# Rescheduling the output projection, row turns and router around the attention loop on TensorE, with matching tail reordering on ScalarE and VectorE

A Trainium2 kernel in raw Bass, reviewed for correctness before it was run.

## The reference

~~~python
import jax, jax.numpy as jnp
from jax import lax
import numpy as np
D_MODEL = 1024
BATCH = 1
SEQ = 1024
DEPTH = 1
DEC_BATCH = 1
DEC_SEQ = 32
PAST_LEN = 256
CHUNK = 64
HEAD_DIM = 64
A_HEADS = D_MODEL // (2 * HEAD_DIM)
A_KV_HEADS = max(1, A_HEADS // 4)
WINDOW = 128
A_PREV_CHUNKS = -(-WINDOW // CHUNK)
A_ROWS = A_PREV_CHUNKS * CHUNK
B_HEADS = D_MODEL // (2 * HEAD_DIM)
B_PREV_CHUNKS = 8
B_ROWS = B_PREV_CHUNKS * CHUNK
REL_CLIP = 128
ROT_DIM = HEAD_DIM // 4
ROPE_THETA = 500000.0
N_GROUPS = 4
EXPERTS_PER_GROUP = 8
TOP_K = 2
EXPERT_FF = D_MODEL // 4
RMS_EPS = 1e-6
MASK_VALUE = -1e30
A_Q = A_HEADS * HEAD_DIM
A_KV = A_KV_HEADS * HEAD_DIM
B_W = B_HEADS * HEAD_DIM
IN_SPLITS = (A_Q, A_Q + A_KV, A_Q + 2 * A_KV, A_Q + 2 * A_KV + B_W, A_Q + 2 * A_KV + 2 * B_W)
IN_WIDTH = A_Q + 2 * A_KV + 3 * B_W
MIX_WIDTH = A_Q + B_W
kernel_name = 'hymba_swa_sink_chunkband_hmoe_step'
def _rmsnorm(x, g):
    xf = x.astype(jnp.float32)
    y = xf * lax.rsqrt(jnp.mean(xf * xf, axis=-1, keepdims=True) + RMS_EPS)
    return (y * g.astype(jnp.float32)).astype(x.dtype)
def _partial_rope(x, pos):
    half = ROT_DIM // 2
    inv_freq = ROPE_THETA ** (-jnp.arange(half, dtype=jnp.float32) / half)
    ang = pos.astype(jnp.float32)[:, None] * inv_freq[None, :]
    cos = jnp.cos(ang)[None, :, None, :]
    sin = jnp.sin(ang)[None, :, None, :]
    xf = x.astype(jnp.float32)
    x1 = xf[..., :half]
    x2 = xf[..., half:ROT_DIM]
    out = jnp.concatenate([x1 * cos - x2 * sin, x2 * cos + x1 * sin, xf[..., ROT_DIM:]], axis=-1)
    return out.astype(x.dtype)
def _attend(q, k, v, q_pos, k_pos, n_prev, sinks, rel_bias):
    n, lq, h, d = q.shape
    hk = k.shape[2]
    g = h // hk
    qg = q.reshape(n, lq, hk, g, d)
    s = jnp.einsum('nqjgd,nsjd->njgqs', qg, k, preferred_element_type=jnp.float32) * (d ** -0.5)
    qc = (q_pos // CHUNK)[:, None]
    kc = (k_pos // CHUNK)[None, :]
    valid = (k_pos[None, :] >= 0) & (kc <= qc) & (kc >= qc - n_prev)
    if rel_bias is not None:
        idx = jnp.clip(k_pos[None, :] - q_pos[:, None], -REL_CLIP, REL_CLIP) + REL_CLIP
        s = s + rel_bias[:, idx].astype(jnp.float32).reshape(hk, g, lq, -1)
    s = jnp.where(valid, s, MASK_VALUE)
    if sinks is not None:
        sk = sinks.astype(jnp.float32).reshape(hk, g, 1, 1)
        m = jnp.maximum(jnp.max(s, axis=-1, keepdims=True), sk)
        e = jnp.exp(s - m)
        p = e / (jnp.sum(e, axis=-1, keepdims=True) + jnp.exp(sk - m))
    else:
        p = jax.nn.softmax(s, axis=-1)
    o = jnp.einsum('njgqs,nsjd->nqjgd', p, v.astype(jnp.float32))
    return o.reshape(n, lq, h, d).astype(q.dtype)
def _chunk_band_attention(q, k, v, n_prev, sinks, rel_bias):
    n, s, h, d = q.shape
    pad = n_prev * CHUNK
    band = pad + CHUNK
    kp = jnp.pad(k, ((0, 0), (pad, 0), (0, 0), (0, 0)))
    vp = jnp.pad(v, ((0, 0), (pad, 0), (0, 0), (0, 0)))
    def one_chunk(c):
        start = c * CHUNK
        qc = lax.dynamic_slice_in_dim(q, start, CHUNK, axis=1)
        kc = lax.dynamic_slice_in_dim(kp, start, band, axis=1)
        vc = lax.dynamic_slice_in_dim(vp, start, band, axis=1)
        q_pos = start + jnp.arange(CHUNK)
        k_pos = start - pad + jnp.arange(band)
        return _attend(qc, kc, vc, q_pos, k_pos, n_prev, sinks, rel_bias)
    out = lax.map(one_chunk, jnp.arange(s // CHUNK))
    return jnp.moveaxis(out, 0, 1).reshape(n, s, h, d)
def _project(x, pos, norm1, w_in, q_norm_a, k_norm_a, q_norm_b, k_norm_b):
    n, l, _ = x.shape
    hx = _rmsnorm(x, norm1)
    z = jnp.einsum('nld,de->nle', hx, w_in)
    qa, ka, va, qb, kb, vb = jnp.split(z, IN_SPLITS, axis=-1)
    qa = qa.reshape(n, l, A_HEADS, HEAD_DIM)
    ka = ka.reshape(n, l, A_KV_HEADS, HEAD_DIM)
    va = va.reshape(n, l, A_KV_HEADS, HEAD_DIM)
    qb = qb.reshape(n, l, B_HEADS, HEAD_DIM)
    kb = kb.reshape(n, l, B_HEADS, HEAD_DIM)
    vb = vb.reshape(n, l, B_HEADS, HEAD_DIM)
    qa = _partial_rope(_rmsnorm(qa, q_norm_a), pos)
    ka = _partial_rope(_rmsnorm(ka, k_norm_a), pos)
    qb = _rmsnorm(qb, q_norm_b)
    kb = _rmsnorm(kb, k_norm_b)
    return qa, ka, va, qb, kb, vb
def _hier_moe(x, w_rg, b_rg, w_re, b_re, w_gate, w_up, w_down):
    n, l, dm = x.shape
    t = x.reshape(n * l, dm)
    g_logits = jnp.einsum('td,dg->tg', t, w_rg, preferred_element_type=jnp.float32) + b_rg.astype(jnp.float32)
    g_prob = jax.nn.softmax(g_logits, axis=-1)
    g_top_p, g_top = lax.top_k(g_prob, 1)
    e_logits = jnp.einsum('td,gde->tge', t, w_re, preferred_element_type=jnp.float32) + b_re.astype(jnp.float32)
    e_sel = jnp.take_along_axis(e_logits, g_top[:, :, None], axis=1)[:, 0]
    e_top_v, e_top = lax.top_k(e_sel, TOP_K)
    e_w = jax.nn.softmax(e_top_v, axis=-1) * g_top_p
    gate_in_group = jnp.einsum('tk,tke->te', e_w, jax.nn.one_hot(e_top, EXPERTS_PER_GROUP, dtype=jnp.float32))
    gate = jax.nn.one_hot(g_top[:, 0], N_GROUPS, dtype=jnp.float32)[:, :, None] * gate_in_group[:, None, :]
    out = jnp.zeros((n * l, dm), jnp.float32)
    for gi in range(N_GROUPS):
        for ei in range(EXPERTS_PER_GROUP):
            a = t @ w_gate[gi, ei]
            b = t @ w_up[gi, ei]
            hdn = jax.nn.silu(a) * b * gate[:, gi, ei, None].astype(t.dtype)
            out = out + jnp.matmul(hdn, w_down[gi, ei], preferred_element_type=jnp.float32)
    return out.astype(x.dtype).reshape(n, l, dm)
def _merge(x, oa, ob, out_norm_a, out_norm_b, w_out, norm2, w_rg, b_rg, w_re, b_re, w_gate, w_up, w_down):
    n, l, _ = x.shape
    oa = _rmsnorm(oa.reshape(n, l, A_Q), out_norm_a)
    ob = _rmsnorm(ob.reshape(n, l, B_W), out_norm_b)
    x = x + jnp.einsum('nle,ed->nld', jnp.concatenate([oa, ob], axis=-1), w_out)
    return x + _hier_moe(_rmsnorm(x, norm2), w_rg, b_rg, w_re, b_re, w_gate, w_up, w_down)
def _layer_prompt(x, proj, attn, post):
    _, s, _ = x.shape
    pos = jnp.arange(s)
    qa, ka, va, qb, kb, vb = _project(x, pos, *proj)
    sinks, rel_bias = attn
    oa = _chunk_band_attention(qa, ka, va, A_PREV_CHUNKS, sinks, None)
    ob = _chunk_band_attention(qb, kb, vb, B_PREV_CHUNKS, None, rel_bias)
    y = _merge(x, oa, ob, *post)
    return y, (ka[:, -A_ROWS:], va[:, -A_ROWS:], kb[:, -B_ROWS:], vb[:, -B_ROWS:])
def _layer_sample(x, ca_k, ca_v, cb_k, cb_v, proj, attn, post):
    _, l, _ = x.shape
    q_pos = PAST_LEN + jnp.arange(l)
    qa, ka, va, qb, kb, vb = _project(x, q_pos, *proj)
    sinks, rel_bias = attn
    wa = ca_k.shape[1]
    wb = cb_k.shape[1]
    oa = _attend(qa, jnp.concatenate([ca_k, ka], axis=1), jnp.concatenate([ca_v, va], axis=1),
                 q_pos, PAST_LEN - wa + jnp.arange(wa + l), A_PREV_CHUNKS, sinks, None)
    ob = _attend(qb, jnp.concatenate([cb_k, kb], axis=1), jnp.concatenate([cb_v, vb], axis=1),
                 q_pos, PAST_LEN - wb + jnp.arange(wb + l), B_PREV_CHUNKS, None, rel_bias)
    y = _merge(x, oa, ob, *post)
    return y, (ka, va, kb, vb)
def setup_inputs(seed: int = 0) -> dict:
    key = jax.random.key(seed)
    ks = jax.random.split(key, 26)
    f32 = jnp.float32
    def nrm(k, shape, scale=1.0):
        return jax.random.normal(k, shape, f32) * scale
    a_rows = min(A_ROWS, PAST_LEN)
    b_rows = min(B_ROWS, PAST_LEN)
    return {
        'x_prompt': nrm(ks[0], (BATCH, SEQ, D_MODEL)),
        'x_sample': nrm(ks[1], (DEC_BATCH, DEC_SEQ, D_MODEL)),
        'cache_a_k': nrm(ks[2], (DEPTH, DEC_BATCH, a_rows, A_KV_HEADS, HEAD_DIM)),
        'cache_a_v': nrm(ks[3], (DEPTH, DEC_BATCH, a_rows, A_KV_HEADS, HEAD_DIM)),
        'cache_b_k': nrm(ks[4], (DEPTH, DEC_BATCH, b_rows, B_HEADS, HEAD_DIM)),
        'cache_b_v': nrm(ks[5], (DEPTH, DEC_BATCH, b_rows, B_HEADS, HEAD_DIM)),
        'norm1': 1.0 + nrm(ks[6], (DEPTH, D_MODEL), 0.02),
        'w_in': nrm(ks[7], (DEPTH, D_MODEL, IN_WIDTH), D_MODEL ** -0.5),
        'q_norm_a': 1.0 + nrm(ks[8], (DEPTH, HEAD_DIM), 0.02),
        'k_norm_a': 1.0 + nrm(ks[9], (DEPTH, HEAD_DIM), 0.02),
        'q_norm_b': 1.0 + nrm(ks[10], (DEPTH, HEAD_DIM), 0.02),
        'k_norm_b': 1.0 + nrm(ks[11], (DEPTH, HEAD_DIM), 0.02),
        'sinks_a': nrm(ks[12], (DEPTH, A_HEADS), 1.0),
        'rel_bias_b': nrm(ks[13], (DEPTH, B_HEADS, 2 * REL_CLIP + 1), 0.5),
        'out_norm_a': 1.0 + nrm(ks[14], (DEPTH, A_Q), 0.02),
        'out_norm_b': 1.0 + nrm(ks[15], (DEPTH, B_W), 0.02),
        'w_out': nrm(ks[16], (DEPTH, MIX_WIDTH, D_MODEL), MIX_WIDTH ** -0.5),
        'norm2': 1.0 + nrm(ks[17], (DEPTH, D_MODEL), 0.02),
        'w_router_group': nrm(ks[18], (DEPTH, D_MODEL, N_GROUPS), D_MODEL ** -0.5),
        'b_router_group': nrm(ks[19], (DEPTH, N_GROUPS), 0.01),
        'w_router_expert': nrm(ks[20], (DEPTH, N_GROUPS, D_MODEL, EXPERTS_PER_GROUP), D_MODEL ** -0.5),
        'b_router_expert': nrm(ks[21], (DEPTH, N_GROUPS, EXPERTS_PER_GROUP), 0.01),
        'w_gate': nrm(ks[22], (DEPTH, N_GROUPS, EXPERTS_PER_GROUP, D_MODEL, EXPERT_FF), D_MODEL ** -0.5),
        'w_up': nrm(ks[23], (DEPTH, N_GROUPS, EXPERTS_PER_GROUP, D_MODEL, EXPERT_FF), D_MODEL ** -0.5),
        'w_down': nrm(ks[24], (DEPTH, N_GROUPS, EXPERTS_PER_GROUP, EXPERT_FF, D_MODEL), EXPERT_FF ** -0.5),
    }
def reference(x_prompt, x_sample, cache_a_k, cache_a_v, cache_b_k, cache_b_v,
              norm1, w_in, q_norm_a, k_norm_a, q_norm_b, k_norm_b, sinks_a, rel_bias_b,
              out_norm_a, out_norm_b, w_out, norm2, w_router_group, b_router_group,
              w_router_expert, b_router_expert, w_gate, w_up, w_down):
    y_p = x_prompt
    y_s = x_sample
    ak_p, av_p, bk_p, bv_p = [], [], [], []
    ak_s, av_s, bk_s, bv_s = [], [], [], []
    for layer in range(DEPTH):
        proj = (norm1[layer], w_in[layer], q_norm_a[layer], k_norm_a[layer], q_norm_b[layer], k_norm_b[layer])
        attn = (sinks_a[layer], rel_bias_b[layer])
        post = (out_norm_a[layer], out_norm_b[layer], w_out[layer], norm2[layer],
                w_router_group[layer], b_router_group[layer], w_router_expert[layer], b_router_expert[layer],
                w_gate[layer], w_up[layer], w_down[layer])
        y_p, st_p = _layer_prompt(y_p, proj, attn, post)
        y_s, st_s = _layer_sample(y_s, cache_a_k[layer], cache_a_v[layer], cache_b_k[layer], cache_b_v[layer],
                                  proj, attn, post)
        ak_p.append(st_p[0]); av_p.append(st_p[1]); bk_p.append(st_p[2]); bv_p.append(st_p[3])
        ak_s.append(st_s[0]); av_s.append(st_s[1]); bk_s.append(st_s[2]); bv_s.append(st_s[3])
    a_k_prompt = jnp.stack(ak_p, axis=0)
    a_v_prompt = jnp.stack(av_p, axis=0)
    b_k_prompt = jnp.stack(bk_p, axis=0)
    b_v_prompt = jnp.stack(bv_p, axis=0)
    a_k_sample = jnp.stack(ak_s, axis=0)
    a_v_sample = jnp.stack(av_s, axis=0)
    b_k_sample = jnp.stack(bk_s, axis=0)
    b_v_sample = jnp.stack(bv_s, axis=0)
    return (y_p, y_s, a_k_prompt, a_v_prompt, b_k_prompt, b_v_prompt,
            a_k_sample, a_v_sample, b_k_sample, b_v_sample)
_drawn_inputs = setup_inputs
def setup_inputs(seed=0):
    import zlib
    import numpy as np
    out = dict(_drawn_inputs(seed))
    spreads = {}
    factors = {'q_norm_a': 4.107,
     'q_norm_b': 8.88,
     'k_norm_b': 7.623,
     'sinks_a': 8.0,
     'out_norm_a': 10.653,
     'b_router_group': 28.294,
     'b_router_expert': 20.542,
     'out_norm_b': 8.0,
     'norm2': 4.264}
    for name, (base, spread) in spreads.items():
        noise = np.random.default_rng([zlib.crc32(name.encode()), seed]).standard_normal(out[name].shape)
        drawn = base * np.exp(spread * noise) if base else spread * noise
        out[name] = __import__('jax').numpy.asarray(drawn.astype(out[name].dtype))
    for name, factor in factors.items():
        out[name] = (out[name] * factor).astype(out[name].dtype)
    return out
~~~

## The kernel before

This version passed the check below.

Parts that the change does not touch are left out, as marked.

~~~python
import numpy as np
import concourse.bass as bass
from concourse import mybir
from contextlib import ExitStack
F32 = mybir.dt.float32
BF16 = mybir.dt.bfloat16
I32 = mybir.dt.int32
ALU = mybir.AluOpType
ACT = mybir.ActivationFunctionType
AXX = mybir.AxisListType.X
D = 1024
P = 128
KD = D // P
SEQ, DEC = 1024, 32
NT = SEQ // P + 1
ROWS = NT * P
HD = 64
HEADS = 8
CACHE_A, CACHE_B = 128, 256
EPS = 1e-6
ARENA = 53200
NG, NE, FF = 4, 32, 256
NR = NG + NE
UNIT = 32
CAP = 3 * UNIT
NSTEP = NE * CAP // P
NOVER = 24
RING = 6
KW = 5 * P
EW = 2 * KD * FF + 2 * D
W_PART = ((0, KD * FF), (KD * FF, 2 * KD * FF), (2 * KD * FF, EW))
FAR = 1 << 20
BIG = 1e30
CHUNK = (512, 256, 512, 512, 512)
Z_BANK = (0, 1, 2, 3, 1)
CHUNK_AT = (0, 4096, 6144, 10240, 14336)
TILE = (0, 1, 2, 3, 4, 5, 6, 8, 7)
PLACE = (0, 1, 2, 3, 4, 5, 6, 8, 7)
SAMPLE, LAST = NT - 2, NT - 1
EARLY = NT - 2
# ... lines 41 to 67 left out
def build(nc, d, o):
    ctx = ExitStack()
    with ctx:
        def sem(name):
            return ctx.enter_context(nc.semaphore(name))
        arena = ctx.enter_context(nc.sbuf_tensor("arena", [P, ARENA], F32))
        ps = ctx.enter_context(nc.psum_tensor("ps", [P, 8 * 512], F32))
        top = [0]
        def place(n, at=None):
            a = top[0] if at is None else at
            if at is None:
                top[0] += n
            assert a + n <= ARENA, (a, n)
# ... lines 81 to 88 left out
        rbias = place(NR)
        logits = place(NT * NR).rearrange("p (t c) -> p t c", c=NR)
        sum_a = logits.rearrange("p t c -> p (t c)")[:, 0:P]
        ssx, rsx = place(2), place(2)
        eps = place(1)
# ... lines 94 to 112 left out
        KC = ROWS + CACHE_B
        ktb = place(4 * KC).rearrange("p (g c) -> p g c", g=4)
        KCA = ROWS + CACHE_A
# ... lines 116 to 178 left out
        top[0] = xc_at + D
        in_row = place(2 * EARLY * P).rearrange("p (n c) -> p n c", n=2 * EARLY)
        assert top[0] <= g_at + D
        top[0] = h2_at + D
        in_block = place(2 * EARLY * 2 * NSTEP).rearrange("p (n a c) -> p n a c", n=2 * EARLY, a=2)
        assert top[0] <= h2_at + 2 * D
        hot_block = junk[:, 0:2 * EARLY * NSTEP].rearrange("p (n c) -> p n c", n=2 * EARLY)
        top[0] = out_from + EW
        cntv = place(NE)
# ... lines 188 to 211 left out
        PT_BANK = (4, 5)
# ... lines 213 to 216 left out
        h2d = nc.dram_tensor("h2_rows", [ROWS, D], F32).ap()
# ... lines 218 to 291 left out
        s_oslot = sem("overflow_tables_ready")
        s_x2o = sem("residual_stored")
        s_w = [[sem(f"expert{j}_{part}_loaded") for part in ("half0", "half1", "down")] for j in range(RING)]
        s_g = [sem(f"rows_gathered{j}") for j in range(3)]
# ... lines 296 to 306 left out
        s_add = [sem(f"expert_out_added{j}") for j in range(2)]
        v_w = sem("overflow_expert_loaded")
        v_gi = sem("overflow_indices_copied")
        v_g = sem("overflow_rows_gathered")
        v_bx = sem("overflow_rows_transposed")
        v_xa = sem("overflow_rows_t_copied_by_act")
        v_xv = sem("overflow_rows_t_copied_by_dve")
        v_gu = sem("overflow_gate_up_made")
        v_sil = sem("overflow_silu_ready")
        v_h = sem("overflow_hidden_ready")
        v_ht = sem("overflow_hidden_transposed")
        v_hta = sem("overflow_hidden_t_copied")
        v_y = sem("overflow_out_made")
        v_ya = sem("overflow_out_copied_by_act")
        v_yv = sem("overflow_out_copied_by_dve")
        v_add = sem("overflow_out_added")
        v_done = sem("overflow_blocks_done")
        v_left = sem("overflow_loop_left")
        s_kv = sem("states_stored")
        s_dve = sem("dve_own")
        s_act = sem("act_own")
        s_pool = sem("pool_own")
        C_TR = 5
        units = [(t, m, 2 * p + r) for t in range(NT) for p in range(4) for m in (0, 1) for r in range(2)]
        NU = len(units)
        NV = NU // 2
        def unit_info(u):
            t, m, h = units[u]
            segs = tile_keys(TILE[t])[m]
            tiles, c = [], 0
            for col, n in segs:
                for k in range(0, n, P):
                    tiles.append((c + k, (col + k) // P, min(P, n - k)))
                c += n
            return t, m, h, segs, tiles, c
        def stat_at(m, h):
            return h // 4 * 8 + m * 4 + h % 4
        FIRST_OUT = 14
        HALVES = ({12: 1, 13: 1, 14: 1, 15: 2, 16: 1, 17: 1, 18: 1}, {20: 1, 21: 1, 22: 1, 23: 2, 24: 1, 25: 1, 26: 1})
        HALVES_6 = ({12: 1, 13: 2, 14: 1, 15: 2, 16: 1, 17: 1}, {19: 1, 20: 1, 21: 2, 22: 1, 23: 2, 24: 1})
        def when(t):
            if t == SAMPLE:
                return dict(adds=(12, 14), squares=15, norm=16, turn=9, router=21, logits=None)
            if t == SAMPLE - 1:
                return dict(adds=(17, 24), squares=25, norm=26, turn=14, router=31, logits=33)
            if t == SAMPLE - 2:
                return dict(adds=(18, 26), squares=27, norm=28, turn=15, router=34, logits=41)
            return dict(adds=(18, 26), squares=27, norm=28, turn=15, router=35, logits=43)
        def weights_of(t, g):
            for n, at in enumerate(HALVES_6 if t == SAMPLE - 1 else HALVES):
                n0 = 0
                for s, count in at.items():
                    if s == g:
                        return n, n0, n0 + count
                    n0 += count
            return None
        def turn_of(v):
            for t in range(LAST):
                i = v - 8 * (t + 1)
                if i in (4, 5):
                    return 0, t, i - 4
                if i - when(t)["turn"] in (0, 1):
                    return 1, t, i - when(t)["turn"]
            return None
        def pt_of(u):
            _, m, h = units[u]
            return (pt_a, pt_b)[m][:, h % 2]
        def first_bias(t, m):
            t = TILE[t]
            if t == NT - 1:
                return 0 if m == 0 else 2 * P
            return ((1 - min(t, 1)) if m == 0 else (4 - min(t, 4))) * P
        def pieces(do, u):
            for t in (u // 16 - 3, u // 16 - 2, u // 16 - 1):
                if 0 <= t < LAST:
                    do(t, u - 16 * (t + 1))
        block = ctx.enter_context(nc.Block())
        @block.sync
        def _(sp_):
            def load_x(t, j):
                sp_.dma_start(xt[:, j], d["xT"][t]).then_inc(s_xt[j], 16)
                sp_.dma_start(xr[:, j], d["x"][t]).then_inc(s_xr[j], 16)
            half = KD * CHUNK[0] // 2
            sp_.dma_start(xt[:, 0], d["xT"][0]).then_inc(s_xt[0], 16)
            sp_.dma_start(w_in[:, 0:half], d["w_in"][:, 0:half]).then_inc(s_win[0], 16)
            sp_.dma_start(xr[:, 0], d["x"][0]).then_inc(s_xr[0], 16)
            sp_.wait_ge(s_win0b, 16)
            with sp_.Fori(0, 4) as i:
                for j in range(2):
                    t = i * 2 + j
                    sp_.wait_ge(s_z, i * 10 + (5 * j + 1))
                    sp_.wait_ge(s_ssx, i * 10 + (5 * j + 1))
                    load_x(t + 1, 1 - j)
            sp_.wait_ge(s_z, 1 + 5 * (NT - 1) + 2)
            sp_.dma_start(bm, d["bias"]).then_inc(s_bload, 16)
            sp_.wait_ge(s_z, 1 + 5 * NT)
            sp_.wait_ge(s_ssx, 1 + 5 * NT)
            sp_.wait_ge(s_zn, NT)
            sp_.wait_ge(s_tr, C_TR + 4 * NT)
            sp_.dma_start(g_o, d["g_o"].partition_broadcast(P)).then_inc(s_cload, 16)
# ... lines 407 to 421 left out
            def store_rows(t):
                sp_.wait_ge(s_x2, 2 * (t + 1))
                sp_.dma_start(o["y"][TILE[t] * P:(TILE[t] + 1) * P, :], row[:, t]).then_inc(s_x2o, 16)
                sp_.wait_ge(s_h2, t + 1)
                sp_.dma_start(h2d[TILE[t] * P:(TILE[t] + 1) * P, :], h2[:, t % 2]).then_inc(s_h2o[t % 2], 16)
# ... lines 427 to 431 left out
            def load_expert(e):
                if e >= RING:
                    sp_.wait_ge(s_y, 2 * (last_step(e - RING) + 1))
                for part, (c0, c1) in enumerate(W_PART):
                    sp_.dma_start(ring[e % RING][:, c0:c1], d["wexp"][e, :, c0:c1]).then_inc(s_w[e % RING][part], 16)
            for t in range(NT):
# ... lines 438 to 442 left out
                if t == 6:
                    sp_.wait_ge(s_x2o, 16 * 6)
                    load_expert(0)
            sp_.wait_ge(s_ob, NU // 2)
# ... lines 447 to 463 left out
        def _(pool):
# ... lines 465 to 508 left out
            gather(3)
            pool.wait_ge(s_x2o, 16 * NT)
            for s in range(NSTEP):
                if s + 4 < NSTEP:
# ... lines 513 to 548 left out
        def _(act):
# ... lines 550 to 587 left out
            def chunks_out(t5, t4, t1, tt, j):
# ... lines 589 to 591 left out
                vat = va[:, tt, :] if isinstance(tt, int) else va[:, bass.ds(tt, 1), :].rearrange("p a c -> p (a c)")
                for c, dst in enumerate((z[:, j, 0:512], None, z[:, j, 640:1152], z[:, j, 1152:1664], vbt)):
                    if isinstance(tt, int) and tt == NT - 1:
                        for n in ((0, 1) if c == 0 else (c + 1,)):
# ... lines 596 to 686 left out
            def act_pieces(t, g):
                if t == SAMPLE and g in (11, 13):
                    n = (g - 11) // 2
                    for q in range(4):
                        act.wait_ge(s_pq[q], n + 1)
                    nc.scalar.activation(junk[:, 512 * n:512 * n + 512], bank(6), ACT.Copy).then_inc(s_ppa, 1)
                if g == when(t)["squares"]:
                    act.wait_ge(s_x2, 2 * (t + 1))
                    chain.link(nc.scalar.activation(junk, row[:, t], ACT.Square, scale=D ** -0.5, accum_out=ss2))
                    rstd(rs2, ss2).then_inc(s_s2, 1)
            def turned_out(v):
                turn = turn_of(v)
                if turn is None:
                    return
                kind, t, half = turn
                made, done = ((s_t1, s_ota), (s_t2, s_h2a))[kind]
                act.wait_ge(made, 2 * t + half + 1)
                if kind == 0 and half == 0 and t >= 2:
                    for r in range(2):
                        act.wait_ge(s_r[r], t - 1)
                nc.scalar.activation(turned[t % 2][:, 4 * half:4 * half + 4], bank(5).rearrange("p (g c) -> p g c", g=4),
                                     ACT.Copy).then_inc(done, 1)
            probs(0)
            probs(1)
            for v in range(NV + 3):
                pair_out(v - 3)
                copy_pt(2 * v - 2)
                turned_out(v)
                probs(2 * v + 2)
                if v % 8 == 3 and v >= 8:
                    squares_out(v // 8 - 1)
                pieces(act_pieces, 2 * v)
                copy_pt(2 * v - 1)
                probs(2 * v + 3)
                pieces(act_pieces, 2 * v + 1)
            def choice_exps(n):
                t0, t1 = ((0, EARLY), (EARLY, NT))[n]
                act.wait_ge(s_gx, n + 1)
                nc.scalar.activation(gex[:, t0:t1], gex[:, t0:t1], ACT.Exp).then_inc(s_gxe, 1)
            def second_exps(n):
                t0, t1 = ((0, EARLY), (EARLY, NT))[n]
                act.wait_ge(s_v12, n + 1)
                nc.scalar.activation(e12[:, t0:t1], e12[:, t0:t1], ACT.Exp).then_inc(s_v12e, 1)
            squares_out(LAST)
            choice_exps(0)
            act.wait_ge(s_t1, 2 * LAST + 1)
            for r in range(2):
                act.wait_ge(s_r[r], LAST - 1)
            nc.scalar.activation(turned[LAST % 2][:, 0:4], bank(6).rearrange("p (g c) -> p g c", g=4), ACT.Copy).then_inc(s_ota, 1)
            second_exps(0)
            act.wait_ge(s_x2, 2 * NT)
            chain.link(nc.scalar.activation(turned[SAMPLE % 2].rearrange("p k c -> p (k c)"), row[:, LAST], ACT.Square, scale=D ** -0.5,
                                            accum_out=ss2))
            rstd(rs2, ss2).then_inc(s_s2, 1)
            act.dma_start(o["y"][TILE[LAST] * P:(TILE[LAST] + 1) * P, :], row[:, LAST]).then_inc(s_x2o, 16)
            act.wait_ge(s_t2, 2 * LAST + 1)
            nc.scalar.activation(turned[LAST % 2][:, 0:4], bank(6).rearrange("p (g c) -> p g c", g=4), ACT.Copy).then_inc(s_h2a, 1)
            act.wait_ge(s_h2, NT)
            act.dma_start(h2d[TILE[LAST] * P:(TILE[LAST] + 1) * P, :], h2[:, LAST % 2]).then_inc(s_h2o[LAST % 2], 16)
            choice_exps(1)
            second_exps(1)
            nc.scalar.preload_act_table(ACT.Silu)
            def rows_t_out(s):
                act.wait_ge(s_bx, s + 1)
                nc.scalar.activation(xgt[:, s % 2, 0:4], bank(2).rearrange("p (g c) -> p g c", g=4), ACT.Copy).then_inc(s_xa, 1)
            def expert_out(s):
                act.wait_ge(s_y, 2 * s + 1)
                if s == 0:
                    act.wait_ge(s_x2o, 16 * NT)
                if s == 1:
                    act.wait_ge(s_h, 3)
                if s >= 3:
                    act.wait_ge(s_add[(s - 3) % 2], 16 * ((s - 3) // 2 + 1))
                nc.scalar.activation(yb[:, (s + 2) % 3, 0:512], bank(5), ACT.Copy).then_inc(s_ya, 1)
            rows_t_out(0)
            for s in range(NSTEP):
                act.wait_ge(s_gu, s + 1)
                if s >= 2:
                    act.wait_ge(s_h, s - 1)
                nc.scalar.activation(sil[:, s % 2], bank(s % 2, 0, FF), ACT.Silu).then_inc(s_sil, 1)
                if s == 0:
                    rows_t_out(1)
                if s >= 1:
                    expert_out(s - 1)
                if s + 2 < NSTEP:
                    rows_t_out(s + 2)
                act.wait_ge(s_ht, s + 1)
# ... lines 774 to 795 left out
        def _(dve):
# ... lines 797 to 901 left out
            def logits_out(t):
                dve.wait_ge(s_lg, t + 1)
                nc.vector.tensor_tensor(logits[:, t], bank(6, 256, 256 + NR), rbias, ALU.add).then_inc(s_rv, 1)
            def dve_pieces(t, g):
                adds = when(t)["adds"]
                if g in adds:
                    residual(t, adds.index(g), 6)
                if g == when(t)["norm"]:
                    dve.wait_ge(s_s2, t + 1)
                    if t >= 2:
                        dve.wait_ge(s_h2o[t % 2], 16 * (t // 2))
                        dve.wait_ge(s_t2, 2 * (t - 1))
                    nc.vector.scalar_tensor_tensor(h2[:, t % 2], row[:, t], rs2, g2, ALU.mult, ALU.mult).then_inc(s_h2, 1)
                if g == when(t)["router"]:
                    logits_t_out(t)
                if g == when(t)["logits"]:
                    logits_out(t)
            def biased(u):
# ... lines 920 to 928 left out
                b0 = first_bias(t, m)
                at = scores_at(m, u % 2, width)
                add = bm[:, h, b0:b0 + width] if m else maska[:, b0:b0 + width]
                nc.vector.tensor_tensor_reduce(
                    out=sp[:, u % 4, 0:width], in0=ps[:, at:at + width], in1=add, scale=-1.0,
                    scalar=nsinks[:, h:h + 1] if m == 0 else 3e38, op0=ALU.add, op1=ALU.min,
                    accum_out=negm[:, t % 2, c:c + 1]).then_inc(s_sp, 1)
# ... lines 936 to 938 left out
            for v in range(NV + 3):
                copy_pt(2 * v - 2)
                biased(2 * v + 2)
                pieces(dve_pieces, 2 * v)
                divide(v - 3)
                copy_pt(2 * v - 1)
                biased(2 * v + 3)
                if v % 8 == 3 and v >= 8:
                    norm_out(v // 8 - 1)
                pieces(dve_pieces, 2 * v + 1)
            dve.wait_ge(s_rload, 16 * 10)
            tt_, ts_, red = nc.vector.tensor_tensor, nc.vector.tensor_scalar, nc.vector.tensor_reduce
            def wide(x, n):
                return x.broadcast_to([P, x.shape[1], n])
            def top_one(values, best, scratch, at, hot, iota, n):
                link(red(best, values, AXX, ALU.max))
                link(tt_(scratch, values, wide(best, n), ALU.is_lt))
                link(ts_(scratch, scratch, 1000.0, None, ALU.mult))
                link(tt_(scratch, scratch, iota, ALU.add))
                link(red(at, scratch, AXX, ALU.min))
                link(tt_(hot, iota, wide(at, n), ALU.is_equal))
            def choose_group(t0, t1):
                dve.wait_ge(s_rv, t1)
                n = t1 - t0
                logit, gmx_, geq_, idx_, goh_, gex_, m32_ = (x[:, t0:t1] for x in (logits, gmx, geq, idx, goh, gex, m32))
                gl, el = logit[:, :, 0:NG], logit[:, :, NG:NR]
                top_one(gl, gmx_, geq_, idx_, goh_, c_iota[:, 0:NG].unsqueeze(1).broadcast_to([P, n, NG]), NG)
# ... lines 966 to 982 left out
            def weights(t0, t1):
# ... lines 984 to 986 left out
                link(red(gsum_, gex_, AXX, ALU.add))
                link(nc.vector.reciprocal(gp_, gsum_))
                dve.wait_ge(s_v12e, n)
                link(ts_(v1_, e12_, 1.0, None, ALU.add))
                link(nc.vector.reciprocal(v1_, v1_))
                link(tt_(w12_[:, :, 0:1], v1_, gp_, ALU.mult))
                link(tt_(w12_[:, :, 1:2], w12_[:, :, 0:1], e12_, ALU.mult))
                for k, x in enumerate((idx1, idx2)):
                    link(nc.vector.scalar_tensor_tensor(base[:, t0:t1, k:k + 1], x[:, t0:t1], float(CAP),
                                                        c_far[:, t0:t1].unsqueeze(2), ALU.mult, ALU.add))
            def rows_and_blocks(t0, t1):
                slots_, sloti_, slotr_, slotb_, rf, bf = (x[:, t0:t1] for x in (slots, sloti, slotr, slotb, slotrf, slotbf))
                link(nc.vector.tensor_copy(sloti_, slots_))
                ts_(slotr_, sloti_, P - 1, None, ALU.bitwise_and)
                link(ts_(slotb_, sloti_, 7, None, ALU.logical_shift_right))
                nc.vector.tensor_copy(rf, slotr_)
                link(nc.vector.tensor_copy(bf, slotb_))
            def find_slots(t0, t1):
                dve.wait_ge(s_cum, 1 if t0 == 0 else 2)
                pos = ps[:, 0:NT * NE].rearrange("p (t c) -> p t c", t=NT)[:, t0:t1]
                slots_, rank_, base_ = (x[:, t0:t1] for x in (slots, rank, base))
                for k, (oh, hit) in enumerate(((oh1, eq), (oh2, m2))):
                    link(tt_(hit[:, t0:t1], oh[:, t0:t1], pos, ALU.mult))
                    link(red(rank_[:, :, k:k + 1], hit[:, t0:t1], AXX, ALU.add))
                link(ts_(slots_, rank_, CAP - 0.5, float(FAR), ALU.is_gt, ALU.mult))
                link(tt_(slots_, slots_, rank_, ALU.add))
                link(tt_(slots_, slots_, base_, ALU.add))
                rows_and_blocks(t0, t1)
            def pairs(x, n0, n1, c):
                return x.rearrange("p t k -> p (t k)")[:, n0:n1].unsqueeze(2).broadcast_to([P, n1 - n0, c])
            def row_masks(n0, n1, row_):
                return tt_(row_, pairs(slotrf, n0, n1, P), c_row.unsqueeze(1).broadcast_to([P, n1 - n0, P]), ALU.is_equal)
            def block_masks(n0, n1, block_, hot, done):
                link(tt_(hot, pairs(slotbf, n0, n1, NSTEP), c_block.unsqueeze(1).broadcast_to([P, n1 - n0, NSTEP]), ALU.is_equal))
                tt_(block_[:, :, 0], hot, pairs(c_token, n0, n1, NSTEP), ALU.mult)
                tt_(block_[:, :, 1], hot, pairs(w12, n0, n1, NSTEP), ALU.mult).then_inc(done, 1)
            logits_out(SAMPLE)
            dve.wait_ge(s_x2o, 16 * (NT - 1))
            choose_group(0, EARLY)
            norm_out(LAST)
            dve.wait_ge(s_t1, 2 * NT)
            nc.vector.tensor_copy(turned[LAST % 2][:, 4:8], bank(7).rearrange("p (g c) -> p g c", g=4)).then_inc(s_otv, 1)
            choose_first(0, EARLY)
            choose_second(0, EARLY)
            residual(LAST, 0, 6)
            weights(0, EARLY)
            find_slots(0, EARLY)
            residual(LAST, 1, 7)
            row_masks(0, 2 * EARLY, in_row)
            dve.wait_ge(s_s2, NT)
            dve.wait_ge(s_h2o[LAST % 2], 16 * (LAST // 2))
            dve.wait_ge(s_t2, 2 * (LAST - 1))
            nc.vector.scalar_tensor_tensor(h2[:, LAST % 2], row[:, LAST], rs2, g2, ALU.mult, ALU.mult).then_inc(s_h2, 1)
            dve.wait_ge(s_h2o[SAMPLE % 2], 16 * (SAMPLE // 2 + 1))
            block_masks(0, 2 * EARLY, in_block, hot_block, s_in)
            dve.wait_ge(s_t2, 2 * NT)
            nc.vector.tensor_copy(turned[LAST % 2][:, 4:8], bank(7).rearrange("p (g c) -> p g c", g=4)).then_inc(s_h2v, 1)
            logits_t_out(LAST)
            logits_out(LAST)
            for choose in (choose_group, choose_first, choose_second):
                choose(EARLY, NT)
            weights(EARLY, NT)
            find_slots(EARLY, NT)
            row_masks(2 * EARLY, 2 * NT, late_row)
            block_masks(2 * EARLY, 2 * NT, late_block, late_hot, s_in)
            link(nc.vector.tensor_copy(cntv, ps[:, NT * NE:NT * NE + NE]))
            dve.wait_ge(s_tab, 1)
            ts_(slot_token, bank(1, 0, NSTEP), float(FAR), None, ALU.add)
            nc.vector.tensor_copy(slot_weight, bank(1, NSTEP, 2 * NSTEP)).then_inc(s_slot, 1)
            def count_blocks():
                link(tt_(cmp8, cntv.unsqueeze(2).broadcast_to([P, NE, 8]),
                         c_steps.unsqueeze(1).broadcast_to([P, NE, 8]), ALU.is_gt))
                link(red(nblk, cmp8, AXX, ALU.add))
                link(nc.vector.tensor_copy(incl, nblk))
                for n, (a, b) in enumerate(((incl, incl2), (incl2, incl), (incl, incl2), (incl2, incl), (incl, incl2))):
                    k = 1 << n
                    nc.vector.tensor_copy(b[:, 0:k], a[:, 0:k])
                    link(tt_(b[:, k:NE], a[:, k:NE], a[:, 0:NE - k], ALU.add))
                link(tt_(excl, incl2, nblk, ALU.subtract))
                link(ts_(cmpb, incl2, c_part, None, ALU.is_le))
                red(bexp, cmpb, AXX, ALU.add).then_inc(s_bx1, 1)
            def overflow_slots():
# ... lines 1069 to 1071 left out
                nc.vector.tensor_copy(ctl[0:1, 0:NOVER + 1], ctlf[0:1, 0:NOVER + 1]).then_inc(s_ctl, 1)
                for k, (oh, hit) in enumerate(((oh1, eq), (oh2, m2))):
                    link(tt_(hit, oh, excl.unsqueeze(1).broadcast_to([P, NT, NE]), ALU.mult))
                    link(red(base[:, :, k:k + 1], hit, AXX, ALU.add))
# ... lines 1076 to 1084 left out
            def expert_out(s):
                dve.wait_ge(s_y, 2 * s + 2)
                if s == 0:
                    dve.wait_ge(s_x2o, 16 * NT)
                if s >= 3:
                    dve.wait_ge(s_add[(s - 3) % 2], 16 * ((s - 3) // 2 + 1))
# ... lines 1091 to 1133 left out
        def _(pe):
# ... lines 1135 to 1138 left out
            pe.sem_inc(v_bx, 1)
            def keep_busy(n, b=2):
                for _ in range(n):
                    mm(bank(b, 0, P), ident, ident, start=True, stop=True)
# ... lines 1143 to 1177 left out
            def transposes(t2, t1, j):
                pe.wait_ge(s_zna, t1)
                for c0, n, bk, at, freed, v in ((0, 4, 5, 0, s_tea, 1), (512, 1, 4, 0, s_tev, 1),
                                                (1152, 4, 6, 0, s_tea, 2), (640, 4, 7, 0, s_tev, 2)):
                    if c0 == 1152:
                        pe.wait_ge(s_zn, t1)
                    pe.wait_ge(freed, t2 + v)
                    for g in range(n):
                        ins = nc.tensor.transpose(bank(bk, at + g * P, at + g * P + P), z[:, j, c0 + g * P:c0 + g * P + P], ident)
                    ins.then_inc(s_tr, 1)
            project(0, 1, 0, first=True)
# ... lines 1189 to 1197 left out
            pe.wait_ge(s_zev, 5 * (NT - 1) + 3 + 5)
            keep_busy(14)
            transposes(2 * (NT - 1), NT, 0)
            keep_busy(6)
            def scores(v):
                if v >= NV:
# ... lines 1204 to 1217 left out
                for i in range(len(runs)):
                    for r in range(2):
# ... lines 1220 to 1222 left out
                        else:
                            c, step, col = runs[i]
                        at = scores_at(m, r, width) + c
                        assert at // 512 == (at + step - 1) // 512
                        q = qt[a:a + HD, t, 4 * m + p, :]
                        kt = kta[a:a + HD] if m == 0 else ktb[a:a + HD, p]
                        ins = mm(ps[:, at:at + step], q, kt[:, col:col + step], start=True, stop=True)
                        if i == len(runs) - 1:
                            ins.then_inc(s_qk[r], 1)
            def transpose_probs(u):
# ... lines 1233 to 1239 left out
                cut = (len(tiles) + 1) // 2
                for i, (c, _, n) in enumerate(tiles):
                    dst = bank(4, i * P, i * P + P) if i < cut else bank(5, (i - cut) * P, (i - cut) * P + P)
                    ins = nc.tensor.transpose(dst[0:n], sp[:, u % 4, c:c + n], ident)
                ins.then_inc(s_pt, 1)
            def values(v):
                if not 0 <= v < NV:
                    return
# ... lines 1248 to 1250 left out
                if v >= 1:
                    pe.wait_ge(s_ott, v)
                for i, (c, vt, n) in enumerate(tiles):
                    for r in range(2):
                        a = r * HD if m == 0 else (h + r) * HD
# ... lines 1256 to 1268 left out
            def turn_h2(t, half, b):
# ... lines 1270 to 1272 left out
                ins.then_inc(s_t2, 1)
            def router(t):
                if t == LAST:
                    pe.wait_ge(s_h2a, 2 * LAST + 1)
                    pe.wait_ge(s_h2v, 1)
                else:
                    pe.wait_ge(s_h2a, 2 * t + 2)
                if t < SAMPLE:
                    pe.wait_ge(s_x2, 2 * t + (4 if t == SAMPLE - 1 else 3))
                elif t == SAMPLE:
                    pe.wait_ge(s_rv, t)
                for c in range(KD):
# ... lines 1285 to 1289 left out
            def turn_logits(t):
                pe.wait_ge(s_lt, t + 1)
                if t < SAMPLE - 1:
                    pe.wait_ge(s_x2, 2 * t + 4)
                pe.wait_ge(s_rm, 2)
                mm(bank(6, 256, 256 + NR), lt, sum_r, start=True, stop=True).then_inc(s_lg, 1)
            def pe_pieces(t, g):
                if t == SAMPLE and g in (11, 13):
                    n = (g - 11) // 2
                    if n == 0:
                        pe.wait_ge(s_ota, 2 * t + 2)
                        pe.wait_ge(s_x2, 2 * t)
                        pe.wait_ge(s_rv, t - 1)
                    else:
                        pe.wait_ge(s_x2, 2 * t + 1)
                    for c in range(KD):
                        q = c % 4 * DEC
                        ins = mm(bank(6)[q:q + DEC], turned[t % 2][:, c, 0:DEC], w_out[:, c, 512 * n:512 * n + 512],
                                 start=(c < 4), stop=(c >= 4), tile_position=(0, q))
                        if c >= 4:
                            ins.then_inc(s_pq[c - 4], 1)
                if t == SAMPLE and g in (12, 14):
                    n = (g - 12) // 2
                    pe.wait_ge(s_ppa, n + 1)
                    mm(bank(6), sum_c, junk[:, 512 * n:512 * n + 512], start=True, stop=True).then_inc(s_op, 1)
                part = None if t == SAMPLE else weights_of(t, g)
                if part is not None:
                    n, c0, c1 = part
                    if n == 0 and c0 == 0:
                        pe.wait_ge(s_cload, 16 * 5)
                        pe.wait_ge(s_ota, 2 * t + 2)
                        if t >= 1:
                            pe.wait_ge(s_x2, 2 * t)
                        if t >= 2:
                            pe.wait_ge(s_rv, t - 1)
                    if n == 1 and c0 == 0:
                        pe.wait_ge(s_x2, 2 * t + 1)
                        if t >= 1:
                            pe.wait_ge(s_lt, t)
                    for c in range(c0, c1):
                        ins = mm(bank(6), turned[t % 2][:, c], w_out[:, c, 512 * n:512 * n + 512], start=(c == 0), stop=(c == KD - 1))
                    if c1 == KD:
                        ins.then_inc(s_op, 1)
                if g == when(t)["router"]:
                    router(t)
                if g == when(t)["logits"]:
                    turn_logits(t)
            def turn_rows(v):
                turn = turn_of(v)
                if turn is None:
                    return
                kind, t, half = turn
                pe.wait_ge(s_pta, min(2 * v - 1, NU))
                if half == 0:
                    pe.wait_ge((s_og, s_h2)[kind], (2 * (t + 1), t + 1)[kind])
                else:
                    pe.wait_ge((s_ota, s_h2a)[kind], 2 * t + 1)
                if kind == 1:
                    turn_h2(t, half, 5)
                    return
                for c in range(4):
                    k = 4 * half + c
                    ins = nc.tensor.transpose(bank(5, c * P, c * P + P), row[:, t, k * P:k * P + P], ident)
                ins.then_inc(s_t1, 1)
            def rows_turned(v):
                turn = turn_of(v)
                if turn is not None:
                    kind, t, half = turn
                    pe.wait_ge((s_ota, s_h2a)[kind], 2 * t + half + 1)
            pe.wait_ge(s_cache, 16 * 4)
            pe.wait_ge(s_zev, 5 * NT + 5)
            scores(0)
            for v in range(NV + 3):
                if v == 1:
                    pe.wait_ge(s_tea, 2 + 2 * NT)
                    pe.wait_ge(s_tev, 2 + 2 * NT)
                transpose_probs(2 * v - 2)
                scores(v + 1)
                turn_rows(v)
                pieces(pe_pieces, 2 * v)
                values(v - 2)
                pair_back(v - 3)
                rows_turned(v)
                transpose_probs(2 * v - 1)
                pieces(pe_pieces, 2 * v + 1)
                if 1 <= v < FIRST_OUT:
                    keep_busy(5 - v // 4, 6)
            turn_logits(SAMPLE)
            keep_busy(16)
            pe.wait_ge(s_og, 2 * NT)
            pe.wait_ge(s_rv, LAST)
            for half in range(2):
                for c in range(4):
                    k = 4 * half + c
                    ins = nc.tensor.transpose(bank(6 + half, c * P, c * P + P), row[:, LAST, k * P:k * P + P], ident)
                ins.then_inc(s_t1, 1)
            keep_busy(3)
            pe.wait_ge(s_ota, 2 * LAST + 1)
            pe.wait_ge(s_otv, 1)
            def last_out(n):
                for c in range(KD):
                    ins = mm(bank(6 + n), turned[LAST % 2][:, c], w_out[:, c, 512 * n:512 * n + 512], start=(c == 0), stop=(c == KD - 1))
                ins.then_inc(s_op, 1)
            def positions(t0, t1):
                for t in range(t0, t1):
                    for s in range(t + 1):
                        ins = mm(ps[:, t * NE:t * NE + NE], tri if s == t else ones, mb[:, s], start=(s == 0), stop=(s == t))
                return ins
            last_out(0)
            pe.wait_ge(s_mb, 1)
            positions(0, EARLY).then_inc(s_cum, 1)
            last_out(1)
            keep_busy(17)
            pe.wait_ge(s_h2, NT)
            for half in range(2):
                turn_h2(LAST, half, 6 + half)
            keep_busy(3)
            router(LAST)
            keep_busy(2)
            turn_logits(LAST)
            pe.wait_ge(s_in, 1)
            for n in range(2 * EARLY):
                mm(bank(1, 0, 2 * NSTEP), in_row[:, n], in_block[:, n].rearrange("p a c -> p (a c)"), start=(n == 0), stop=False)
            keep_busy(17)
            pe.wait_ge(s_mb, 2)
            pe.wait_ge(s_rv, NT)
            positions(EARLY, NT)
            for s in range(NT):
                ins = mm(ps[:, NT * NE:NT * NE + NE], ones, mb[:, s], start=(s == 0), stop=(s == NT - 1))
            ins.then_inc(s_cum, 1)
            keep_busy(12)
            pe.wait_ge(s_in, 2)
            for n in range(4):
                ins = mm(bank(1, 0, 2 * NSTEP), late_row[:, n], late_block[:, n].rearrange("p a c -> p (a c)"),
                         start=False, stop=(n == 3))
            ins.then_inc(s_tab, 1)
            keep_busy(20)
            pe.wait_ge(s_slot, 1)
            def rows_t(s):
# ... lines 1429 to 1523 left out
INS = ["xT", "x", "w_in", "g1", "ident", "g64", "rope", "sinks", "rbias", "ckb", "cka", "cvb", "cva", "bias", "maskb",
       "maska", "g_o", "w_out", "g2", "wr", "steps", "block", "iota", "valid", "far", "token", "row", "part", "sum4",
       "tri", "ones", "wexp"]
OUTS = {"y": [ROWS, D], "ka_p": [P, P], "va_p": [P, P], "kb_p": [P, 4, 512], "vb_p": [P, 4, 512],
        "ka_s": [P, DEC], "va_s": [DEC, P], "kb_s": [P, 4, DEC], "vb_s": [DEC, 512]}
def kernel(**inputs):
# ... lines 1530 to 1534 left out
    L = {}
# ... lines 1536 to 1595 left out
    for name in INS:
        arr = np.ascontiguousarray(L[name])
        arrays["in_" + name] = arr
        d[name] = nc.dram_tensor("in_" + name, arr.shape, mybir.dt.from_np(arr.dtype), kind="ExternalInput").ap()
    for name, shape in OUTS.items():
        o[name] = nc.dram_tensor("out_" + name, shape, F32, kind="ExternalOutput").ap()
# ... lines 1602 to 1612 left out
~~~

## The change

The change shifts the output-projection matmuls, residual adds, row turns and router steps of tiles 0 to 3 to later slots of the attention pipeline, with separate schedules for the last prompt tiles. On TensorE, the probability transposes are issued ahead of `values(v - 2)`. The router and logit work is split into `route_pieces` and runs at the end of each trip, so the engine reaches critical transposes sooner. In the tail, the last tile's turned rows are copied out before the expert choice starts, which lets the last projection begin earlier.

~~~diff
--- before.py
+++ after.py
@@ -340,21 +340,24 @@
                 c += n
             return t, m, h, segs, tiles, c
         def stat_at(m, h):
             return h // 4 * 8 + m * 4 + h % 4
-        FIRST_OUT = 14
-        HALVES = ({12: 1, 13: 1, 14: 1, 15: 2, 16: 1, 17: 1, 18: 1}, {20: 1, 21: 1, 22: 1, 23: 2, 24: 1, 25: 1, 26: 1})
+        FIRST_OUT = 15
+        HALVES = ({14: 1, 15: 2, 16: 1, 17: 1, 18: 1, 19: 1, 20: 1}, {22: 1, 23: 2, 24: 1, 25: 1, 26: 1, 27: 1, 28: 1})
+        HALVES_5 = ({14: 1, 15: 2, 16: 1, 17: 2, 18: 1, 19: 1}, {20: 1, 21: 1, 22: 1, 23: 2, 24: 1, 25: 1, 26: 1})
         HALVES_6 = ({12: 1, 13: 2, 14: 1, 15: 2, 16: 1, 17: 1}, {19: 1, 20: 1, 21: 2, 22: 1, 23: 2, 24: 1})
         def when(t):
             if t == SAMPLE:
-                return dict(adds=(12, 14), squares=15, norm=16, turn=9, router=21, logits=None)
+                return dict(adds=(12, 14), squares=15, norm=16, turns=(4, 5, 9, 10), router=21, logits=None)
             if t == SAMPLE - 1:
-                return dict(adds=(17, 24), squares=25, norm=26, turn=14, router=31, logits=33)
+                return dict(adds=(17, 24), squares=25, norm=26, turns=(4, 5, 14, 15), router=31, logits=33)
             if t == SAMPLE - 2:
-                return dict(adds=(18, 26), squares=27, norm=28, turn=15, router=34, logits=41)
-            return dict(adds=(18, 26), squares=27, norm=28, turn=15, router=35, logits=43)
+                return dict(adds=(19, 26), squares=27, norm=28, turns=(4, 6, 15, 16), router=33, logits=41)
+            if t == SAMPLE - 3:
+                return dict(adds=(20, 28), squares=29, norm=30, turns=(4, 6, 16, 17), router=35, logits=43)
+            return dict(adds=(20, 28), squares=29, norm=30, turns=(4, 6, 16, 18), router=37, logits=45)
         def weights_of(t, g):
-            for n, at in enumerate(HALVES_6 if t == SAMPLE - 1 else HALVES):
+            for n, at in enumerate(HALVES_6 if t == SAMPLE - 1 else HALVES_5 if t == SAMPLE - 2 else HALVES):
                 n0 = 0
                 for s, count in at.items():
                     if s == g:
                         return n, n0, n0 + count
@@ -362,12 +365,11 @@
             return None
         def turn_of(v):
             for t in range(LAST):
                 i = v - 8 * (t + 1)
-                if i in (4, 5):
-                    return 0, t, i - 4
-                if i - when(t)["turn"] in (0, 1):
-                    return 1, t, i - when(t)["turn"]
+                turns = when(t)["turns"]
+                if i in turns:
+                    return turns.index(i) // 2, t, turns.index(i) % 2
             return None
         def pt_of(u):
             _, m, h = units[u]
             return (pt_a, pt_b)[m][:, h % 2]
@@ -727,13 +729,13 @@
                 t0, t1 = ((0, EARLY), (EARLY, NT))[n]
                 act.wait_ge(s_v12, n + 1)
                 nc.scalar.activation(e12[:, t0:t1], e12[:, t0:t1], ACT.Exp).then_inc(s_v12e, 1)
             squares_out(LAST)
-            choice_exps(0)
             act.wait_ge(s_t1, 2 * LAST + 1)
             for r in range(2):
                 act.wait_ge(s_r[r], LAST - 1)
             nc.scalar.activation(turned[LAST % 2][:, 0:4], bank(6).rearrange("p (g c) -> p g c", g=4), ACT.Copy).then_inc(s_ota, 1)
+            choice_exps(0)
             second_exps(0)
             act.wait_ge(s_x2, 2 * NT)
             chain.link(nc.scalar.activation(turned[SAMPLE % 2].rearrange("p k c -> p (k c)"), row[:, LAST], ACT.Square, scale=D ** -0.5,
                                             accum_out=ss2))
@@ -1020,13 +1022,13 @@
                 link(tt_(hot, pairs(slotbf, n0, n1, NSTEP), c_block.unsqueeze(1).broadcast_to([P, n1 - n0, NSTEP]), ALU.is_equal))
                 tt_(block_[:, :, 0], hot, pairs(c_token, n0, n1, NSTEP), ALU.mult)
                 tt_(block_[:, :, 1], hot, pairs(w12, n0, n1, NSTEP), ALU.mult).then_inc(done, 1)
             logits_out(SAMPLE)
-            dve.wait_ge(s_x2o, 16 * (NT - 1))
-            choose_group(0, EARLY)
             norm_out(LAST)
             dve.wait_ge(s_t1, 2 * NT)
             nc.vector.tensor_copy(turned[LAST % 2][:, 4:8], bank(7).rearrange("p (g c) -> p g c", g=4)).then_inc(s_otv, 1)
+            dve.wait_ge(s_x2o, 16 * (NT - 1))
+            choose_group(0, EARLY)
             choose_first(0, EARLY)
             choose_second(0, EARLY)
             residual(LAST, 0, 6)
             weights(0, EARLY)
@@ -1329,8 +1331,9 @@
                     for c in range(c0, c1):
                         ins = mm(bank(6), turned[t % 2][:, c], w_out[:, c, 512 * n:512 * n + 512], start=(c == 0), stop=(c == KD - 1))
                     if c1 == KD:
                         ins.then_inc(s_op, 1)
+            def route_pieces(t, g):
                 if g == when(t)["router"]:
                     router(t)
                 if g == when(t)["logits"]:
                     turn_logits(t)
@@ -1366,15 +1369,17 @@
                 transpose_probs(2 * v - 2)
                 scores(v + 1)
                 turn_rows(v)
                 pieces(pe_pieces, 2 * v)
-                values(v - 2)
                 pair_back(v - 3)
                 rows_turned(v)
                 transpose_probs(2 * v - 1)
                 pieces(pe_pieces, 2 * v + 1)
+                values(v - 2)
+                pieces(route_pieces, 2 * v)
+                pieces(route_pieces, 2 * v + 1)
                 if 1 <= v < FIRST_OUT:
-                    keep_busy(5 - v // 4, 6)
+                    keep_busy(14 if v == 11 else 5 - v // 4, 6)
             turn_logits(SAMPLE)
             keep_busy(16)
             pe.wait_ge(s_og, 2 * NT)
             pe.wait_ge(s_rv, LAST)
~~~

## The check

The check is the build for the chip, then a run in the instruction-level simulator with its race detector on. The run must end, and the outputs must be finite and agree with the reference within bounds. The ways it can end:

A. it passes
B. a data race: two accesses to the same memory (SBUF, PSUM or DRAM) that nothing orders, a PSUM bank conflict among them
C. a semaphore race: a wait that different increments can meet, or an increment or clear that is not ordered with a wait and can change what the wait sees
D. deadlock or hang: instructions wait on each other for ever, whether the build finds the cycle, the simulator stops, or the run times out
E. NaN or inf turns up in an output or on the way
F. wrong values: finite, but they differ from the reference by more than the check allows
G. a read of memory that was never written or still holds another tile's data, or an access out of bounds
H. the build refuses the kernel: no space, an operand or instruction that the hardware rules do not allow, or a check of the builder such as low-precision accumulation
I. the chip stops the program with an error

## The review, before the run

**Least trusted: router slots against the next tile's first residual add.** Bank 6 is shared by the projection halves and the router. `router(t)` therefore waits `pe.wait_ge(s_x2, 2 * t + (4 if t == SAMPLE - 1 else 3))`. For t < 6 that count is reached by `residual(t+1, 0)`, since `s_x2` rises by two per tile.

Absolute slot is u = 16(t+1) + g:

| t | first add | router |
|---|---|---|
| 3 | 84 | 101 |
| 4 | 100 | 115 |
| 5 | 96+19 = 115 | 96+33 = 129 |
| 6 | 112+17 = 129 | 143 |

- Router(3) at 101 follows add(4,0) at 100, which is safe.
- Router(4) is at 115, and add(5,0) is also at 115.
- Router(5) is at 129, and add(6,0) is also at 129.

Before the change these were add 114 against router 115, and add 129 against router 130.

TensorE handles the tie. In trip v = 57, `pieces(pe_pieces, 115)` finishes half 0 of tile 5 (`HALVES_5` ends at 19). `route_pieces` then calls `router(4)`, which waits for `s_x2` >= 11.

VectorE does not handle it. `pieces` walks `for t in (u // 16 - 3, u // 16 - 2, u // 16 - 1)`, so at u = 115 the order is t = 4, 5, 6. `dve_pieces(4, 35)` comes first and calls `logits_t_out(4)`, which has to wait for `router(4)`'s result. Only afterwards does `dve_pieces(5, 19)` issue `residual(5, 0)`, the eleventh increment of `s_x2`.

TensorE waits for the add, and VectorE, an in-order stream, waits for the router in front of that add. `s_x2` stays at 10 and neither side moves. ScalarE then starves too. Tiles 5 and 6 repeat the cycle at u = 129. The body of `logits_t_out` is not shown, but it cannot read the router's PSUM result without that wait.

**Second: bank of `values` and `pair_back`.** `pair_back(v - 3)` now precedes `values(v - 2)`. Formerly, `values` probably followed the previous `divide` through VectorE's `copy_pt`, because `divide(v - 3)` stands before `copy_pt(2 * v - 1)`. Now `values(v - 2)` may run beside `divide(v - 3)`. If both results share a bank, that is the collision that the Trainium skill's "PSUM — Partial Sum Buffer" describes for a TensorE write against a VectorE read. The destinations are not shown, so this stays open. Such a race would show up early, around v = 3.

**Checked and safe:**
- Matmul counts: each half in `HALVES`, `HALVES_5` and `HALVES_6` sums to 8, so `c1 == KD` is reached once per half.
- Turn slots: 12, 14, 20, 22, 24, … 56, 57, 60, 61, 63, 64, 68–71, 73, 74 are distinct, and 74 is the last trip.
- `rows_turned(v)` still precedes `transpose_probs(2 * v - 1)`, so bank 5 is free when it is rewritten.
- `keep_busy(..., 6)` stops after v = 14; the first projection matmul is at u = 30, v = 15.
- `turned`: router(t−2) ends at t's g = 5 or earlier, before the turn at g = 8; ScalarE also waits on `s_r`.
- `turn_logits` slots 61, 77, 93, 109, 123, 137 each follow the second add (60, 76, 92, 108, 122, 136). The next half 0 starts later and waits on `s_rv`.
- `router(6)` at 143 needs `s_x2` >= 16; that add is at 142.
- `router(7)` at 149 lies inside the last trip.
- Norm slots 30, 30, 28, 26 and 16 precede the h2 turns at g = 32, 32, 30, 28 and 18.
- Tail: `choice_exps(0)` after the copy agrees with VectorE's order `norm_out(LAST)`, copy, `choose_group`; the `s_x2o` guard moved with `choose_group`.
- Shapes, dtypes and arithmetic are unchanged.

Chances: A 5%, B 13%, C 1%, D 77%, E 1%, F 1%, G 1%, H 0.5%, I 0.5%.

Forecast: D.

## The result

The version deadlocked.

~~~text
DeadlockException: Deadlock detected!
simulate(): machine quiescent with 37 timeline(s) still parked — deadlock:
  core 0 I-156: parked on SemWait { wait: SyncWait { sync_type: semaphore, id: 165, ant_name: Some("residual_added"), wait_mode: sem_ge_imm, wait_value: Some(12), wait_reg: None }, receive_overhead_ns: 0 }
  core 0 I-1957: parked on SemWait { wait: SyncWait { sync_type: semaphore, id: 145, ant_name: Some("probs_transposed"), wait_mode: sem_ge_imm, wait_value: Some(115), wait_reg: None }, receive_overhead_ns: 4 }
  core 0 I-389: parked on SemWait { wait: SyncWait { sync_type: semaphore, id: 178, ant_name: Some("logits_copied"), wait_mode: sem_ge_imm, wait_value: Some(9), wait_reg: None }, receive_overhead_ns: 8 }
  core 0 I-4068: parked on SemWait { wait: SyncWait { sync_type: semaphore, id: 174, ant_name: Some("logits_t_part0_made"), wait_mode: sem_ge_imm, wait_value: Some(5), wait_reg: None }, receive_overhead_ns: 11 }
  core 0 I-7290: parked on DeviceAcquire { device: Engine { engine: PE, component: WAIT_STAGE }, role: OTHER, parts: DeviceParts { mask: 65535, mode: 0 } }
  core 0 I-7290: parked on SemWait { wait: SyncWait { sync_type: semaphore, id: 165, ant_name: Some("residual_added"), wait_mode: sem_ge_imm, wait_value: Some(11), wait_reg: None }, receive_overhead_ns: 29 }
  core 0 I-7291: parked on DeviceAcquire { device: Engine { engine: PE, component: WAIT_STAGE }, role: OTHER, parts: DeviceParts { mask: 65535, mode: 0 } }
  core 0 I-7292: parked on DeviceAcquire { device: Engine { engine: PE, component: WAIT_STAGE }, role: OTHER, parts: DeviceParts { mask: 65535, mode: 0 } }
  core 0 I-7293: parked on DeviceAcquire { device: Engine { engine: PE, component: WAIT_STAGE }, role: OTHER, parts: DeviceParts { mask: 65535, mode: 0 } }
  core 0 I-7294: parked on DeviceAcquire { device: Engine { engine: PE, component: WAIT_STAGE }, role: OTHER, parts: DeviceParts { mask: 65535, mode: 0 } }
  core 0 I-7295: parked on DeviceAcquire { device: Engine { engine: PE, component: WAIT_STAGE }, role: OTHER, parts: DeviceParts { mask: 65535, mode: 0 } }
  core 0 I-7296: parked on DeviceAcquire { device: Engine { engine: PE, component: WAIT_STAGE }, role: OTHER, parts: DeviceParts { mask: 65535, mode: 0 } }
  core 0 I-7297: parked on DeviceAcquire { device: Engine { engine: PE, component: WAIT_STAGE }, role: OTHER, parts: DeviceParts { mask: 65535, mode: 0 } }
  Core 0: PE waits for DVE, DVE waits for PE.
  The program has branches, so an instruction said to be still to come may never run.
[cut]
~~~

## The repair

A later version passed the same check. Against the failing version:

~~~diff
--- before.py
+++ after.py
@@ -908,18 +908,19 @@
                 adds = when(t)["adds"]
                 if g in adds:
                     residual(t, adds.index(g), 6)
                 if g == when(t)["norm"]:
                     dve.wait_ge(s_s2, t + 1)
                     if t >= 2:
                         dve.wait_ge(s_h2o[t % 2], 16 * (t // 2))
                         dve.wait_ge(s_t2, 2 * (t - 1))
                     nc.vector.scalar_tensor_tensor(h2[:, t % 2], row[:, t], rs2, g2, ALU.mult, ALU.mult).then_inc(s_h2, 1)
+            def dve_logits(t, g):
                 if g == when(t)["router"]:
                     logits_t_out(t)
                 if g == when(t)["logits"]:
                     logits_out(t)
             def biased(u):
                 if u >= NU:
                     return
                 t, m, h, segs, tiles, width = unit_info(u)
                 c = stat_at(m, h)
@@ -942,18 +943,19 @@
                 copy_pt(2 * v - 2)
                 biased(2 * v + 2)
                 pieces(dve_pieces, 2 * v)
                 divide(v - 3)
                 copy_pt(2 * v - 1)
                 biased(2 * v + 3)
                 if v % 8 == 3 and v >= 8:
                     norm_out(v // 8 - 1)
                 pieces(dve_pieces, 2 * v + 1)
+                pieces(dve_logits, 2 * v + 1)
             dve.wait_ge(s_rload, 16 * 10)
             tt_, ts_, red = nc.vector.tensor_tensor, nc.vector.tensor_scalar, nc.vector.tensor_reduce
             def wide(x, n):
                 return x.broadcast_to([P, x.shape[1], n])
             def top_one(values, best, scratch, at, hot, iota, n):
                 link(red(best, values, AXX, ALU.max))
                 link(tt_(scratch, values, wide(best, n), ALU.is_lt))
                 link(ts_(scratch, scratch, 1000.0, None, ALU.mult))
                 link(tt_(scratch, scratch, iota, ALU.add))
~~~

## Which parts matter

Each of these was run through the same check:

- only the part of the repair at lines 917 to 917 (from `if g == when(t)["router"]:`) of the failing version: deadlocked, as before

## Why

**The two slots that collide.** `pieces` gives tile t the local slot g = u − 16(t + 1). The change moves tile 5 (`SAMPLE - 2`) to `adds=(19, 26)` and gives tile 4 (`SAMPLE - 3`) `router=35`.

- The first residual add of tile 5 falls at u = 96 + 19 = 115.
- The router of tile 4 falls at u = 80 + 35 = 115.

Before the change the add was at 96 + 18 = 114 and the router at 115.

The same tie appears at u = 129. `router=33` of tile 5 gives 96 + 33, and the first add of tile 6 gives 112 + 17. Before, that router was at 130. The run stopped before that point.

**PE, in code order, trip v = 57.** `pieces(pe_pieces, 2 * v + 1)` reaches `pe_pieces(5, 19)`, which ends half 0 of tile 5, since the first map of `HALVES_5` ends at 19. Later in the same trip `route_pieces` calls `router(4)`. Its wait is `pe.wait_ge(s_x2, 2 * t + (4 if t == SAMPLE - 1 else 3))`, which is 11. The adds of tiles 0 to 4 give 10, so the eleventh increment is `residual(5, 0)`.

**DVE, in code order, the same u.** `for t in (u // 16 - 3, u // 16 - 2, u // 16 - 1)` gives tiles 4, 5, 6. `dve_pieces(4, 35)` comes first and calls `logits_t_out(4)`, which needs the router's result. `dve_pieces(5, 19)`, which holds `residual(5, 0)`, comes after it. DVE waits for PE's router, and PE waits for an add that stands behind DVE's wait.

**The message fits.**
- The PE wait `residual_added` >= 11 is the router wait of tile 4.
- `logits_t_part0_made` >= 5 matches, by its name, the fifth router (tile 4). The body of `logits_t_out` and that semaphore's declaration are left out.
- `residual_added` >= 12 matches `store_rows(5)`, which waits for 2 · 6.
- `probs_transposed` >= 115 matches the transposes of u = 114, which PE issues only in trip 58, assuming one increment per unit.

The last two waits are downstream. So is `logits_copied` >= 9, which needs all nine logits; its line cannot be told for certain.

**Why only one side broke.** The change took the router out of `pe_pieces` into `route_pieces`, after both projection passes of the trip. On PE a tie therefore resolves in the right order. `dve_pieces` kept add and router copy in one function called tile by tile, oldest first, so there the tie resolves in the wrong order.

**The repair.** `def dve_logits(t, g):` splits the router and logits branches out of `dve_pieces`. `pieces(dve_logits, 2 * v + 1)` runs them after both `dve_pieces` passes of the trip. At u = 115 DVE now issues `residual(5, 0)` first, `s_x2` reaches 11, the router runs, and `logits_t_out(4)` follows. At u = 129 the same order holds. The single call is enough because every router and logits slot is odd: 37, 35, 33, 31, 21 and 45, 43, 41, 33. This removes the cycle itself; no wait was weakened.

Both added lines are needed. The `def` line alone was run and deadlocked. By the code it leaves the branches in a function nobody calls, so no `logits_t_out` runs in the loop and PE's waits on `s_lt` go unmet. Where that run stopped is not printed. The call line alone would name an undefined function (not run). The repair has no unrelated lines.

Merely moving the routers of tiles 4 and 5 to a later slot than the adds would not be a repair by the code (not run). PE opens half 1 of tile 5 at u = 116 and of tile 6 at u = 131 with `pe.wait_ge(s_lt, t)`, and `pe_pieces` runs ahead of `route_pieces` in each trip, so the later router would stand behind a wait for its own logits.

## On a chip

It would hang on a chip too: each engine waits on a semaphore that the other raises only later in its own in-order stream. This rests on the code's order and on the Trainium skill's "Debugging Trainium Hangs", which lists an unsatisfiable set of semaphore waits as a cause of kernel hangs; no chip run is shown.

## The review in hindsight

The review was right, in letter and in place. The deciding step was to turn every local slot into an absolute one, which showed add and router both at 115 and again at 129, and then to read the order inside `pieces` on each engine separately. Its predicted wait, `s_x2` at 11, is in the tool's message; the value 10 is not printed there but follows from the code. It also noted rightly that PE handles the tie and DVE does not.

Its second suspicion, the order of `values` and `pair_back`, gave 13% to a race. The repaired version keeps that order and passed the same check, so nothing shown supports it. The review had said that the bank destinations were not printed and left the point open, which was fair.

## What to carry to other kernels

When software-pipelined work is moved between slots, convert each local slot to an absolute one and list, for every cross-tile wait, the slot of the waiter and of the increment it needs. Where the two fall in one slot or one loop trip, the call order inside it decides, and it must be read on each engine. If a stage is split out on the engine that produces a result, check the consuming engine's call order for the same stage. Here one slot of lead turned into a tie, and that was enough for a deadlock.
